# A change to a kernel

A Trainium2 kernel in raw Bass. Each change is traced through the code before it is run; then its result is given, and at the end why.

## The inputs

From the reference program:

~~~python
D_MODEL = 1024
BATCH = 1
SEQ = 256
DEPTH = 1
N_BRANCH = 4
BRANCH_W = D_MODEL // 2
DN_HEADS = 4
DN_DK = BRANCH_W // DN_HEADS
DN_DV = BRANCH_W // DN_HEADS
DN_CHUNK = 64
CONV_W = 4
GM_GROUPS = 4
GM_CH = BRANCH_W // GM_GROUPS
GM_CHUNK = 128
SW_HEADS = 8
SW_KV_HEADS = 2
SW_HD = BRANCH_W // SW_HEADS
SW_WINDOW = 128
SW_BLOCK = 128
MEM_LEN = 256
XM_HEADS = 4
XM_HD = BRANCH_W // XM_HEADS
EPS = 1e-6
NEG_INF = -1e30
IN_SPLITS = [
    3 * BRANCH_W,
    BRANCH_W,
    DN_HEADS,
    DN_HEADS,
    2 * BRANCH_W,
    BRANCH_W,
    SW_HEADS * SW_HD,
    SW_KV_HEADS * SW_HD,
    SW_KV_HEADS * SW_HD,
    BRANCH_W,
    XM_HEADS * XM_HD,
    BRANCH_W,
    N_BRANCH * D_MODEL,
]
D_IN = sum(IN_SPLITS)
DEPTH_2 = 2
N_MIXERS = 2
RMS_EPS = 1e-6
FFN_HIDDEN = 2816
Q_BLOCK = 128
NEG = -1e30
MLA_HEADS = 16
MLA_Q_LORA = 384
MLA_KV_LORA = 256
MLA_NOPE = 64
MLA_ROPE = 32
MLA_V = 64
ROPE_THETA = 10000.0
NSA_HEADS = 16
NSA_GROUPS = 4
NSA_QK = 64
NSA_V = 64
def setup_inputs(seed=0):
    out = dict(first_inputs(seed))
    for name, value in second_inputs(seed + 1).items():
        if name != "x":
            out[name + "_2"] = value
    return out
def setup_inputs(seed=0):
    import zlib
    import numpy as np
    out = dict(_drawn_inputs(seed))
    spreads = {}
    factors = {'norm_mem': 5.956,
     'sinks': 6.086,
     'ffn_norm_a_2': 8.0,
     'mix_norm_2': 8.0,
     'ffn_norm_b_2': 8.0,
     'final_norm_2': 32.648,
     'mla_q_norm_2': 8.0,
     'mla_kv_norm_2': 8.0,
     'nsa_cmp_pos_k_2': 22.44,
     'nsa_cmp_pos_v_2': 30.912,
     'rel_bias_2': 4.884}
    for name, (base, spread) in spreads.items():
        noise = np.random.default_rng([zlib.crc32(name.encode()), seed]).standard_normal(out[name].shape)
        drawn = base * np.exp(spread * noise) if base else spread * noise
        out[name] = __import__('jax').numpy.asarray(drawn.astype(out[name].dtype))
    for name, factor in factors.items():
        out[name] = (out[name] * factor).astype(out[name].dtype)
    return out
~~~

## The kernel

This version passes the check below. Parts that the changes do not touch are left out, as marked.

~~~python
import numpy as np
from contextlib import ExitStack
import concourse.bass as bass
from concourse import mybir
F32 = mybir.dt.float32
F32R = mybir.dt.float32r
ALU = mybir.AluOpType
ACT = mybir.ActivationFunctionType
AX = mybir.AxisListType
P = 128
S = 256
TT = S // P
D = 1024
KC = D // P
TW = 2048
CW = TW // KC
SLOTS = 3
EPS = 1e-6
# ... lines 19 to 22 left out
NBR = 4
DN_H = 4
SW_H, SW_KV, SW_D, SW_WIN = 8, 2, 64, 128
XM_H = 4
MLA_H, MLA_QL, MLA_KVL, MLA_N, MLA_R, MLA_V = 16, 384, 256, 64, 32, 64
# ... lines 28 to 30 left out
NCMP = (S - CMP_L) // CMP_ST + 1
BUCKETS = 32
PAIRS = TT * DN_H
def plan():
# ... lines 35 to 37 left out
    t += ["gmv0", "gmv1", "gmu0", "gmu1", "gmz0", "gmz1"]
    t += ["ba"] + [f"dn{j}" for j in range(6)] + ["dnz0", "dnz1"]
    for n in range(NBR):
        for half in range(2):
# ... lines 42 to 48 stand in the diff
    t += [f"nsao{j}" for j in range(4)]
    t += ffn_names(3)
    return t + ["pad"]
def ffn_names(f):
# ... lines 53 to 56 left out
PLAN = plan()
USED = {"ba": KC * P, "ng": KC * P, "uq0": 1536, "uq1": 1536, "uq2": 1536, "uq3": 1536}
TILE = {n: i for i, n in enumerate(PLAN)}
NT = len(PLAN)
PLAIN = [n for n in PLAN if n[0] not in "fu" and n[:4] != "gate" and n != "pad"]
UNIT = {n: i for i, n in enumerate(PLAIN)}
# ... lines 63 to 170 left out
    last = np.concatenate([win_m[:, 512:640], np.zeros((D, 64), np.float32), rope, rope[:, 16:],
                           rope[:, :16]], axis=1)
# ... lines 173 to 177 left out
    kv = wukv.reshape(MLA_KVL, MLA_H, 2, 64)
# ... lines 179 to 213 left out
def build(nc, A, out):
    ctx = ExitStack()
    with ctx:
# ... lines 217 to 224 left out
        xs = sb("xs", [P, TT, D])
        nt = sb("nt", [P, 2, KC, S], F32R)
        nth, ntl = nt[:, 0], nt[:, 1]
# ... lines 228 to 231 left out
        SCR = 14336
        with nc.sbuf_tensor("scr_a", [P, 2048], F32), nc.sbuf_tensor("nt_y", [P, 2, KC, S], F32R) as nt_y, \
                nc.sbuf_tensor("scr_b", [P, 3072], F32), nc.sbuf_tensor("nt_m", [P, 2, KC, S], F32R) as nt_m:
            pass
        scr = sb("scr", [P, SCR])
        with nc.sbuf_tensor("yth", [P, NBR, 4, S], F32R) as yth, \
                nc.sbuf_tensor("ytl", [P, NBR, 4, S], F32R) as ytl:
# ... lines 239 to 241 left out
        late = sb("late", [P, 7168])
        ps = [ctx.enter_context(nc.psum_tensor(f"ps{i}", [P, 512], F32)) for i in range(4)]
# ... lines 244 to 247 left out
        def carve(memory, sizes, base=0):
            got, at = {}, base
            for name, size in sizes:
                got[name] = memory[:, at:at + size]
                at += size
            assert at <= memory.shape[1], (at, sizes)
            return got
        def c_(name, w):
            return con[:, CON[name]:CON[name] + w]
        ident, upto, before, ones = (c_(n, P) for n in ("ident", "upto", "before", "ones"))
        causal, window = c_("causal", 256), c_("window", 256)
        used_small = [0]
        def tiny(w):
            used_small[0] += w
            assert used_small[0] <= 1000
            return small[:, used_small[0] - w:used_small[0]]
        def r3(ap, a):
            return ap.rearrange("p (a b) -> p a b", a=a)
        def vcol(name, c):
            return vec[:, VEC[name] + c:VEC[name] + c + 1]
# ... lines 268 to 270 left out
        at_s = [at_buf["s"][:, 0:512], at_buf["s"][:, 512:1024], xs[:, 0, 0:512]]
# ... lines 272 to 274 left out
        gm = carve(scr, [("u", 1024), ("z", 1024), ("v", 1024), ("w", 512), ("wt", 512), ("sq", 1024)], 2048)
        dn = carve(scr, [("cin", 3108), ("cact", 3072), ("tok", 3072), ("kb", 1024), ("rw", 512),
                         ("kt", 1024), ("qt", 1024), ("qgt", 512), ("kd", 512)])
# ... lines 278 to 284 stand in the diff
        ns["kw"] = scr[:, ns_xk_at:ns_xk_at + 2048]
        nl = carve(late, [("w1", 4096), ("y", 2048), ("vc", 1024)])
        nt_ = carve(late, [("hot", 512), ("tbl", 16), ("line", 512)], 4096)
        sems = {}
        def s_(name):
            if name not in sems:
                sems[name] = ctx.enter_context(nc.semaphore(name))
            return sems[name]
        raw_here = [s_(f"raw_here{i}") for i in range(SLOTS)]
        w_high, w_low, w_used = s_("w_high"), s_("w_low"), s_("w_used")
        bank_done = [s_("bank_done0"), s_("bank_done1")]
# ... lines 296 to 299 left out
        def split_high(act, t, i=None):
            act.wait_ge(raw_here[t % SLOTS], val(16 * (t // SLOTS + 1), by(i, 16)))
            if t >= SLOTS:
                act.wait_ge(w_used, val(t - SLOTS + 1, by(i, SLOTS)))
            n = TW if i is not None else USED.get(PLAN[t], TW)
            nc.scalar.activation(high[t % SLOTS][:, 0:n], raw[t % SLOTS][:, 0:n], ACT.Copy).then_inc(w_high, 1)
        def split_low(dve, t, i=None):
            dve.wait_ge(w_high, val(t + 1, by(i, SLOTS)))
            n = TW if i is not None else USED.get(PLAN[t], TW)
            nc.vector.tensor_tensor(low[t % SLOTS][:, 0:n], raw[t % SLOTS][:, 0:n],
                                    high[t % SLOTS][:, 0:n].bitcast(F32), ALU.subtract).then_inc(w_low, 1)
        def plain_free(name):
            return UNIT[name] // 2
        def bank_of(name):
            return 4 + UNIT[name] % 2
        class Chain:
            def __init__(self, eng, name):
                self.eng, self.sem, self.n = eng, s_(name), 0
            def mark(self, ins):
                ins.then_inc(self.sem, 1)
                self.n += 1
            def link(self, ins):
                self.mark(ins)
                self.eng.wait_ge(self.sem, self.n)
            def join(self):
                self.eng.wait_ge(self.sem, self.n)
        as3 = lambda ap, n: ap.rearrange("p (t c) -> p t c", t=n)
        NTM, NTY = (nt_m[:, 0], nt_m[:, 1]), (nt_y[:, 0], nt_y[:, 1])
        TURNS = {
            "mem": (xs, 8, "mem", nth, ntl), "pre": (xs, 8, "pre", nth, ntl),
# ... lines 330 to 337 stand in the diff
        }
        turn_at, n_ = {}, 0
        for name, spec in TURNS.items():
            turn_at[name] = n_
            n_ += (spec[1] + 1) // 2
        turned, turn_high, turn_low = s_("turned"), s_("turn_high"), s_("turn_low")
# ... lines 344 to 346 left out
        def pe_turn(pe, name, waits={}):
            src = TURNS[name][0]
            for b, count, chunks in turn_banks(name):
                if b in waits:
                    pe.wait_ge(*waits[b])
                for c in chunks:
                    for t in range(TT):
                        at = 256 * (c - 2 * b) + P * t
                        last = nc.tensor.transpose(ps[b][:, at:at + P], src[:, t, P * c:P * c + P], ident)
                last.then_inc(turned, 1)
        def act_turn(act, name):
            _, _, gain, high_, _ = TURNS[name]
            for b, count, chunks in turn_banks(name):
                act.wait_ge(turned, count)
                if gain is None:
                    n = len(chunks)
                    last = nc.scalar.activation(high_[:, 2 * b:2 * b + n, :], r3(ps[b][:, 0:256 * n], n), ACT.Copy)
                else:
                    for c in chunks:
                        at = 256 * (c - 2 * b)
                        last = nc.scalar.activation(high_[:, c, :], ps[b][:, at:at + 256], ACT.Copy,
                                                    scale=vcol(gain, c))
                last.then_inc(turn_high, 1)
        def dve_turn(dve, name):
            _, _, gain, high_, low_ = TURNS[name]
            for b, count, chunks in turn_banks(name):
                dve.wait_ge(turn_high, count)
                if gain is None:
                    n = len(chunks)
                    last = nc.vector.tensor_tensor(low_[:, 2 * b:2 * b + n, :], r3(ps[b][:, 0:256 * n], n),
                                                   high_[:, 2 * b:2 * b + n, :].bitcast(F32), ALU.subtract)
                else:
                    for c in chunks:
                        at = 256 * (c - 2 * b)
                        last = nc.vector.scalar_tensor_tensor(
                            out=low_[:, c, :], in0=ps[b][:, at:at + 256], scalar=vcol(gain, c),
                            in1=high_[:, c, :].bitcast(F32), op0=ALU.mult, op1=ALU.subtract)
                last.then_inc(turn_low, 1)
        def turn_done(name):
            return turn_at[name] + len(turn_banks(name))
# ... lines 387 to 390 left out
        PARTS = 4
        def updated(name, part=PARTS - 1):
            return PARTS * UPDATES.index(name) + part + 1
# ... lines 394 to 401 stand in the diff
        norm_rs = {n: tiny(TT) for n in NORMS}
        half_rs = {n: tiny(TT) for n in LATE}
        power = tiny(16)
# ... lines 405 to 409 left out
        def act_norm(act, name):
            src = norm_src.get(name, x)
            for t in range(TT):
                if name == "mem":
                    act.wait_ge(mem_here[t], 16)
                if name == "pre":
                    act.wait_ge(x_here, 16)
                if name in NORM_OF:
                    act.wait_ge(x_ready, updated(NORM_OF[name], 2 + t if by_rows(name) else PARTS - 1))
                nc.scalar.activation(xs[:, t, :], src[:, t, :], ACT.Square,
                                     accum_out=norm_ss[name][:, t:t + 1]).then_inc(norm_sum, 1)
# ... lines 421 to 429 left out
        def root_here(eng, name, t=TT - 1):
            eng.wait_ge(norm_root, TT * NORMS.index(name) + t + 1)
        def dve_norm(dve, name, gain=None):
            src = norm_src.get(name, x)
            for t in range(TT):
                root_here(dve, name, t)
                root = norm_rs[name][:, t:t + 1]
                if gain is None:
                    ins = nc.vector.tensor_scalar(xs[:, t, :], src[:, t, :], root, None, ALU.mult)
                else:
                    ins = nc.vector.scalar_tensor_tensor(out=xs[:, t, :], in0=src[:, t, :], scalar=root, in1=gain,
                                                         op0=ALU.mult, op1=ALU.mult)
                ins.then_inc(norm_scaled, 1)
        def pe_norm(pe, name):
            n = SCALED.index(name)
            for t in range(TT):
                pe.wait_ge(norm_scaled, TT * n + t + 1)
                for b, _, chunks in turn_banks(name):
                    for c in chunks:
                        at = 256 * (c - 2 * b) + P * t
# ... lines 450 to 456 stand in the diff
        root_row = scr[:, SCR - 256:SCR]
        def late_bank(name, c):
            bank = ps[((6, 7, 0, 2) if by_rows(name) else (0, 1, 2, 3))[c // 2]]
            return bank[:, S * (c % 2):S * (c % 2) + S]
        def late_at(name, chunk):
            return KC * LATE.index(name) + chunk + 1
        def pair_at(name, chunk):
            return PARTS * LATE.index(name) + chunk // 2 + 1
        def pe_late_turn(pe, name, t, chunks, part):
            pe.wait_ge(x_ready, updated(NORM_OF[name], part))
            for c in chunks:
                ins = nc.tensor.transpose(late_bank(name, c)[:, P * t:P * t + P], x[:, t, P * c:P * c + P], ident)
                if t == TT - 1 and c % 2:
                    ins.then_inc(late_turned, 1)
# ... lines 471 to 473 left out
        def act_late_turn(act, name, chunks):
            for c in chunks:
                if c % 2 == 0:
                    act.wait_ge(late_turned, pair_at(name, c))
                ins = nc.scalar.activation(nth[:, c, :], late_bank(name, c), ACT.Copy, scale=vcol(LATE_GAIN[name], c))
                if c % 2:
                    ins.then_inc(late_high, 1)
        def dve_late_turn(dve, name, chunks):
            for c in chunks:
                dve.wait_ge(late_high, pair_at(name, c))
                nc.vector.scalar_tensor_tensor(out=ntl[:, c, :], in0=late_bank(name, c), scalar=vcol(LATE_GAIN[name], c),
                                               in1=nth[:, c, :].bitcast(F32), op0=ALU.mult,
# ... lines 486 to 492 stand in the diff
            nc.gpsimd.tensor_scalar(half_rs[name], norm_rs[name], 0.5, 1.0, ALU.mult, ALU.mult)
            for t in range(TT):
# ... lines 495 to 512 stand in the diff
            nc.tensor.matmul(out_, stat[0], mov[1], start=False, stop=False, skip_group_check=True)
            return nc.tensor.matmul(out_, stat[1], mov[0], start=False, stop=last, skip_group_check=True)
        def slot(t, k, w):
            return [h[t % SLOTS][:, 0:k * w].rearrange("p (k w) -> p k w", k=k) for h in (high, low)]
        def weights_here(pe, t, i=None):
            pe.wait_ge(w_low, val(t + 1, by(i, SLOTS)))
        def turned_chunk(pe, name, k):
# ... lines 520 to 522 left out
            elif name is not None and k % 2 == 0:
                pe.wait_ge(turn_low, turn_at[name] + k // 2 + 1)
        def by_feature(out_, wt, col, act_, ks, k0=0, pe=None, after=None):
            for k in range(ks):
                turned_chunk(pe, after, k)
                last = split_product(out_, [w[:, k, col:col + P] for w in wt],
                                     [a[:, k0 + k, :] for a in act_], k == 0, k == ks - 1)
            return last
# ... lines 531 to 538 left out
        def by_token(out_, wt, col, n, act_, ks, t, k0=0, pe=None, after=None):
            for k in range(ks):
                turned_chunk(pe, after, k)
                last = split_product(out_, [a[:, k0 + k, P * t:P * t + P] for a in act_],
                                     [w[:, k, col:col + n] for w in wt], k == 0, k == ks - 1)
            return last
        NT_ = (nth, ntl)
        def pe_plain(pe, name, kind, after=None, acts=NT_):
            t, out_ = TILE[name], ps[bank_of(name)]
            weights_here(pe, t)
            if UNIT[name] >= 2:
                pe.wait_ge(bank_done[UNIT[name] % 2], plain_free(name))
            if kind == "F":
                for j in range(2):
                    last = by_feature(out_[:, S * j:S * j + S], slot(t, KC, CW), P * j, acts, KC, 0, pe,
                                      None if j else after)
            elif kind == "T":
                for j in range(TT):
                    last = by_token(out_[:, CW * j:CW * j + CW], slot(t, KC, CW), 0, CW, acts, KC, j, 0, pe,
                                    None if j else after)
            elif kind == "FT":
                by_feature(out_[:, 0:S], slot(t, KC, CW), 0, NT_, KC)
                for j in range(TT):
                    last = by_token(out_[:, S + P * j:S + P * j + P], slot(t, KC, CW), P, P, NT_, KC, j)
            elif kind == "TF":
                for j in range(TT):
                    by_token(out_[:, P * j:P * j + P], slot(t, KC, CW), 0, P, NT_, KC, j, 0, pe,
                             None if j else after)
                last = by_feature(out_[:, S:2 * S], slot(t, KC, CW), P, NT_, KC)
            else:
                last = by_feature(out_[:, 0:S], slot(t, KC, P), 0, NT_, KC)
            last.then_inc(w_used, 1)
        def pe_half(pe, name, kind, j):
            t, out_ = TILE[name], ps[bank_of(name)]
            if j == 0:
                weights_here(pe, t)
                pe.wait_ge(bank_done[UNIT[name] % 2], plain_free(name))
            if kind == "F":
                last = by_feature(out_[:, S * j:S * j + S], slot(t, KC, CW), P * j, NT_, KC)
            else:
# ... lines 579 to 584 stand in the diff
        def bank_read(name, ins):
            ins.then_inc(bank_done[UNIT[name] % 2], 1)
        def wait_bank(eng, name):
            eng.wait_ge(bank_done[UNIT[name] % 2], UNIT[name] // 2 + 1)
# ... lines 589 to 595 left out
        for h in range(SW_H):
            kv = h // (SW_H // SW_KV)
            UNITS.append(dict(q=sw["q"][:, S * (h // 2):S * (h // 2) + S], k=padded(sw["k"], kv, h % 2),
                              v=[r3(sw["v"], TT)[:, t, 64 * kv:64 * kv + 64] for t in range(TT)],
                              d=64, causal=True, mask=window, scale=SW_D ** -0.5))
# ... lines 601 to 613 stand in the diff
        at_scored, at_max, at_exp, at_turned, at_out, at_read = (
            s_(n) for n in ("at_scored", "at_max", "at_exp", "at_turned", "at_out", "at_read"))
        at_copied = [s_("at_copied0"), s_("at_copied1")]
        RING = 6
        at_mx, at_nm, at_sum, at_inv, at_sinkexp = ([tiny(TT) for _ in range(RING)] for _ in range(5))
# ... lines 619 to 627 left out
        def pe_y(pe, name, c):
            src, b = TURNS[name][0], c // 2
            if c == 4:
                pe.wait_ge(turn_low, y_turned(name, 0))
# ... lines 632 to 717 left out
        def copy_probs(eng, a):
# ... lines 719 to 724 left out
            else:
                ins = nc.scalar.activation(at_p[1][:, 0:w], ps[3][:, 0:w], ACT.Copy)
            ins.then_inc(at_copied[a % 2], 1)
        def act_units(act, first, n, lead, sinks=False, y=None):
            for a in range(first, first + n + 2):
# ... lines 730 to 733 left out
                if a < first + n:
# ... lines 735 to 739 left out
                        act.wait_ge(at_read, a - RING + 1)
                    src = at_s[b] if u["causal"] else ps[a % 2]
                    if sinks:
                        nc.scalar.activation(at_sinkexp[r], at_nm[r], ACT.Exp,
# ... lines 744 to 750 stand in the diff
                if y and off == 0 and b >= 0:
                    act_y(act, y, b)
            if y:
                act_y(act, y, 3)
        def dve_units(dve, ch, first, n, evac, lead, sinks=False, y=None):
            for a in range(first, first + n + 4):
                if a == first + 2:
                    lead()
                if a < first + n:
# ... lines 760 to 769 left out
                    else:
                        for t in (1, 0):
                            ch.mark(nc.vector.tensor_reduce(at_mx[r][:, t:t + 1], ps[a % 2][:, cols_of(u, t)],
                                                            AX.X, ALU.max))
                    ch.join()
# ... lines 775 to 780 stand in the diff
                if first <= a - 4:
                    b, r = a % 2, (a - 4) % RING
                    dve.wait_ge(at_exp, a - 3)
                    if sinks:
# ... lines 785 to 795 left out
        def rep(ap, n):
            return ap.unsqueeze(1).broadcast_to([ap.shape[0], n, ap.shape[1]])
# ... lines 798 to 801 left out
        def act_step(act, name):
            if TILE[name] + 2 < NT:
                split_high(act, TILE[name] + 2)
        def dve_step(dve, name):
            if TILE[name] + 2 < NT:
                split_low(dve, TILE[name] + 2)
# ... lines 808 to 832 left out
        pair = lambda ap, n: ap[:, P * n:P * n + P]
# ... lines 834 to 872 left out
        QUARTERS = [(tt, half) for half in range(2) for tt in range(TT)]
        def pe_ffn(pe, f, follow=None):
# ... lines 875 to 973 left out
        def act_ffn(act, f, follow=None):
# ... lines 975 to 1034 left out
        def dve_ffn(dve, f, follow=None):
# ... lines 1036 to 1156 left out
        def merge_split_low(dve, t, i):
            dve.wait_ge(w_high, val(t + 1, by(i, 6)))
            nc.vector.tensor_tensor(low[t % SLOTS][:], raw[t % SLOTS][:], high[t % SLOTS][:].bitcast(F32),
                                    ALU.subtract).then_inc(w_low, 1)
        def dve_merge_branch(dve, n, i=None):
            for half in range(2):
# ... lines 1163 to 1167 left out
                dve.wait_ge(w_used, val(t + 3, by(i, 6)))
                for b in range(2):
# ... lines 1170 to 1175 left out
                        .then_inc(mg_mul, 1)
                    dve.wait_ge(mg_mul, val(q + 1, by(i, 4)))
                    if n == 0 and i is None:
                        ins = nc.vector.tensor_copy(mg["m"][:, c], mg["prod"][:, c])
# ... lines 1180 to 1196 stand in the diff
        (ns_w1, ns_tbl, ns_line, ns_linec, ns_lined, ns_bias, ns_hid, ns_hc, ns_kc, ns_kcd, ns_vc,
         ns_vcd, ns_cs, ns_cm, ns_ce, ns_posed, ns_ct, ns_ctc, ns_co, ns_cy, ns_zero, ns_pos, ns_pos0, ns_gt) = (
            s_("ns_" + n) for n in ("w1", "tbl", "line", "linec", "lined", "bias", "hid", "hc", "kc",
                                    "kcd", "vc", "vcd", "cs", "cm", "ce", "posed", "ct", "ctc", "co", "cy", "zero",
# ... lines 1201 to 1251 left out
        def _(pool):
# ... lines 1253 to 1262 left out
            nc.gpsimd.tensor_scalar(gm_ms, gm_ss, 1.0 / BW, EPS, ALU.mult, ALU.add).then_inc(gm_mean, 1)
            pool.wait_ge(gm_mean, 1)
            nc.gpsimd.tensor_tensor(gm_rs, gm_ms, power[:, 0:TT], ALU.pow).then_inc(gm_root, 1)
# ... lines 1266 to 1268 left out
            nc.gpsimd.tensor_scalar(d_ms, d_ss, 1.0, EPS, ALU.mult, ALU.add).then_inc(dn_mean, 1)
            pool.wait_ge(dn_mean, 1)
            nc.gpsimd.tensor_tensor(d_rs, d_ms, power, ALU.pow).then_inc(dn_root, 1)
            pool.wait_ge(dn_osum, 1)
            nc.gpsimd.tensor_scalar(d_om, d_os, 1.0 / P, EPS, ALU.mult, ALU.add).then_inc(dn_omean, 1)
            pool.wait_ge(dn_omean, 1)
            nc.gpsimd.tensor_tensor(d_or, d_om, power[:, 0:PAIRS], ALU.pow).then_inc(dn_oroot, 1)
            pool.wait_ge(turn_low, turn_done("ya"))
            pool.dma_start(mg["post"], A["post"]).then_inc(mg_post, 16)
            pool.wait_ge(norm_sum, TT * (NORMS.index("post") + 1))
            nc.gpsimd.tensor_scalar(norm_ms["post"], norm_ss["post"], 1.0 / D, EPS, ALU.mult, ALU.add)\
                .then_inc(norm_mean, TT)
            pool.wait_ge(norm_mean, TT * (NORMS.index("post") + 1))
# ... lines 1282 to 1293 stand in the diff
            pool.dma_start(w2s[:, :, :], A["w2"]).then_inc(ns_w1, 16)
            pool.dma_start(poss[:, :, :], A["pos"]).then_inc(ns_w1, 16)
            pool.dma_start(nt_["hot"][0:BIAS_ROWS, :], A["hot"]).then_inc(ns_tbl, 16)
            pool.dma_start(nt_["tbl"][0:BIAS_ROWS, :], A["bucket_bias"]).then_inc(ns_tbl, 16)
            nc.gpsimd.memset(ns["ks"], 0.0).then_inc(zeroed, 1)
# ... lines 1299 to 1321 left out
        def _(act):
# ... lines 1323 to 1431 left out
            nc.scalar.activation(d_wt, ps[2][:, :], ACT.Copy).then_inc(dn_wc, 1)
            act.wait_ge(dn_o0, 2)
            nc.scalar.activation(d_S, ps[6][:, :], ACT.Copy).then_inc(dn_sc, 1)
# ... lines 1435 to 1443 left out
            for j in range(4):
# ... lines 1445 to 1447 left out
                for t in range(TT):
                    last = nc.scalar.activation(xs[:, t, CW * j:CW * j + CW], o[:, t, :], ACT.Square,
                                                accum_out=post_ss[:, 4 * t + j:4 * t + j + 1])
# ... lines 1451 to 1482 stand in the diff
                nc.scalar.activation(mk_[0:64, 4 * b:4 * b + 4:2, :], r3(ps[4 + b][0:64, :], 2), ACT.Copy)\
                    .then_inc(ml_ka, 1)
            act.wait_ge(ml_v, 1)
            nc.scalar.activation(as3(ml["v"], TT)[:, 0, 0:512], ps[2][:, :], ACT.Copy).then_inc(ml_va, 1)
            def act_v():
                act_step(act, "uv")
                act.wait_ge(ml_v, 3)
                nc.scalar.activation(as3(ml["v"], TT)[:, 1, 0:512], ps[4][:, :], ACT.Copy).then_inc(ml_va, 1)
# ... lines 1491 to 1528 left out
        def _(dve):
# ... lines 1530 to 1596 left out
            nc.vector.tensor_tensor(gm["sq"], gm["sq"], gm["u"], ALU.mult).then_inc(gm_y, 1)
            dve.wait_ge(gm_high, 1)
            nc.vector.tensor_tensor(ytl[:, 1], r3(gm["sq"], 4), yth[:, 1].bitcast(F32), ALU.subtract)\
# ... lines 1600 to 1664 left out
            nc.vector.tensor_tensor(r3(dn["kd"], 4), tok[:, 0, 4:8, :], bc(d_ekd[:, 0:4], P), ALU.mult)
# ... lines 1666 to 1743 left out
            for j in range(4):
# ... lines 1745 to 1747 left out
                if j == 3:
                    nc.vector.tensor_reduce(norm_ss["post"], r3(post_ss, TT), AX.X, ALU.add).then_inc(norm_sum, TT)
# ... lines 1750 to 1755 left out
            for j in range(PARTS):
                c = slice(CW * j, CW * j + CW)
                for t in range(TT):
                    last = nc.vector.scalar_tensor_tensor(out=x[:, t, c], in0=as3(mg["o"], TT)[:, t, c],
                                                          scalar=norm_rs["post"][:, t:t + 1], in1=x[:, t, c],
                                                          op0=ALU.mult, op1=ALU.add)
                last.then_inc(x_ready, 1)
# ... lines 1763 to 1787 stand in the diff
                    uq_here(dve, j, b)
                    if j + b:
# ... lines 1790 to 1795 stand in the diff
                nc.vector.tensor_copy(mk_[0:64, 4 * b + 1:4 * b + 4:2, :], r3(ps[4 + b][64:128, :], 2))\
                    .then_inc(ml_kd, 1)
            dve.wait_ge(ml_v, 2)
            nc.vector.tensor_copy(as3(ml["v"], TT)[:, 0, 512:1024], ps[3][:, :]).then_inc(ml_vd, 1)
            def dve_v():
                dve_step(dve, "uv")
                dve.wait_ge(w_used, TILE["uv"] + 1)
                nc.vector.tensor_copy(as3(ml["v"], TT)[:, 1, 512:1024], ps[5][:, :]).then_inc(ml_vd, 1)
# ... lines 1804 to 1908 left out
        def _(pe):
# ... lines 1910 to 2032 left out
                last = nc.tensor.matmul(pair(ps[6], h), pair(dn["kd"], h), pair(d_u, h), start=True, stop=True)
# ... lines 2034 to 2040 left out
            for h in range(DN_H):
                nc.tensor.matmul(pair(ps[0], h), pair(dn["qgt"], h), pair(d_S, h), start=True, stop=False,
                                 skip_group_check=True)
                last = nc.tensor.matmul(pair(ps[0], h), pair(d_A, 4 + h), pair(d_vn, h), start=False, stop=True,
                                        skip_group_check=True)
# ... lines 2046 to 2051 left out
            pe.wait_ge(turn_low, turn_done("ya"))
# ... lines 2053 to 2057 left out
                    pe_merge_gates(pe, 1, half, i)
                    pe_merge_up(pe, 1, half, i)
            pe.wait_ge(mg_sig, 4 * NBR)
            for j in range(4):
# ... lines 2062 to 2104 stand in the diff
                pe.wait_ge(ml_va, 1)
                pe.wait_ge(ml_vd, 1)
            def v_here():
                pe.wait_ge(ml_va, 2)
                pe.wait_ge(ml_vd, 2)
# ... lines 2110 to 2196 left out
~~~

## The check

Each version is built for the chip and then run in the instruction-level simulator with its race detector on. The run must end, and the outputs must be finite and agree with the reference within bounds. A version can fail by a data race, a semaphore race, a deadlock, NaN or inf, wrong values, a read of memory that it has not written, or a refusal by the build. The simulator fills memory that was never written with NaN and refuses most reads of bytes that still belong to an earlier tile.

## Change 1, to the kernel above

~~~diff
--- before.py
+++ after.py
@@ -42,7 +42,7 @@
             t += [f"gate{n}{half}0", f"gate{n}{half}1", f"up{n}{half}"]
     t += [f"out{j}" for j in range(4)]
     t += ffn_names(0)
-    t += ["mlain2", "mlain0", "mlain1"] + [f"uq{j}" for j in range(4)] + ["uk", "uv"]
+    t += ["mlain0", "mlain1", "mlain2"] + [f"uq{j}" for j in range(4)] + ["uk", "uv"]
     t += [f"mlao{j}" for j in range(4)]
     t += ffn_names(1) + ffn_names(2)
     t += ["nkc", "nvc", "nq0", "ng", "nq1", "nq2", "nq3", "nks", "nvs", "nkw", "nvw"]
@@ -278,7 +278,11 @@
         mg = carve(scr, [("sg", 2048), ("prod", 2048), ("m", 2048), ("o", 2048), ("post", 1024)])
         ff = carve(scr, [("sg", 512), ("h", 512), ("g", 512), ("u", 512)])
         ml = carve(scr, [("buf", 2048), ("q", 4096), ("k", 4096), ("v", 2048), ("y", 2048)])
-        mlc = carve(late, [("c", 1280), ("rot", 512), ("kr", 512)])
+        mlc = carve(late, [("rot", 512), ("kr", 512)], 1280)
+        mls = carve(late, [("kv", 512), ("kvn", 512), ("diag", 512)], 4352)
+        mlb = carve(scr, [("sq", 1280), ("rows", 512)])
+        ch_ = yth.rearrange("p n k s -> p (n k) s")[:, 4:9]
+        cl_ = ytl.rearrange("p n k s -> p (n k) s")[:, 0:5]
         ns = carve(scr, [("buf", 2048), ("q", 2048), ("ks", 2048), ("vs", 512), ("vw", 512), ("xk", 1280),
                          ("xv", 1280), ("bias", 4096)])
         ns_xk_at = 2048 + 2048 + 2048 + 512 + 512
@@ -330,8 +334,6 @@
             "ym": (as3(xm["y"], TT), 4, None, yth[:, 3], ytl[:, 3]),
             "yc": (as3(sw["y"], TT), 4, None, yth[:, 2], ytl[:, 2]),
             "ya": (as3(dn["kt"], TT), 4, None, yth[:, 0], ytl[:, 0]),
-            "mx0": (xs, 8, "mx0", nth, ntl),
-            "mlc": (as3(mlc["c"], TT), 5, "qn", nth, ntl),
             "mly": (as3(ml["y"], TT), 8, None) + NTY,
             "mx1": (xs, 8, "mx1", nth, ntl),
             "nsy": (as3(nl["y"], TT), 8, None) + NTY,
@@ -394,8 +396,9 @@
         def by_rows(name):
             return NORM_OF[name].startswith("ffn")
         NORMS = ["mem", "pre", "post", "f0", "mx0", "f1", "f2", "mx1", "f3", "final"]
-        SCALED = ["mem", "pre", "mx0", "mx1", "final"]
-        LATE = ["f0", "f1", "f2", "f3"]
+        SCALED = ["mem", "pre", "mx1", "final"]
+        LATE = ["f0", "mx0", "f1", "f2", "f3"]
+        SPREAD = ["f0", "f1", "f2", "f3"]
         norm_src = {"mem": scr[:, 0:TT * D].rearrange("p (t c) -> p t c", t=TT)}
         norm_ss = {n: tiny(TT) for n in NORMS}
         norm_ms = {n: tiny(TT) for n in NORMS}
@@ -450,7 +453,7 @@
                         last = nc.tensor.transpose(ps[b][:, at:at + P], xs[:, t, P * c:P * c + P], ident)
                     if t == TT - 1:
                         last.then_inc(turned, 1)
-        LATE_GAIN = {"f0": "fa0", "f1": "fb0", "f2": "fa1", "f3": "fb1"}
+        LATE_GAIN = {"f0": "fa0", "mx0": "mx0", "f1": "fb0", "f2": "fa1", "f3": "fb1"}
         late_turned, late_high, late_low, late_diag, late_spread, late_root = (
             s_("late_" + n) for n in ("turned", "high", "low", "diag", "spread", "root"))
         diag = scr[:, SCR - 512:SCR - 256].rearrange("p (t c) -> p t c", t=TT)
@@ -486,7 +489,7 @@
                                                op1=ALU.subtract).then_inc(late_low, 1)
         def pool_late_root(pool, name):
             pool_norm(pool, name)
-            n = LATE.index(name)
+            n = SPREAD.index(name)
             root_here(pool, name)
             if n:
                 pool.wait_ge(late_spread, n)
@@ -495,18 +498,18 @@
                 nc.gpsimd.tensor_scalar(diag[:, t, :], ident, norm_rs[name][:, t:t + 1], 1.0, ALU.mult, ALU.mult)\
                     .then_inc(late_diag, 1)
         def pe_late_root(pe, name):
-            n = LATE.index(name)
+            n = SPREAD.index(name)
             pe.wait_ge(late_diag, TT * (n + 1))
             pe.wait_ge(late_low, late_at(name, KC - 1))
             for t in range(TT):
                 last = nc.tensor.matmul(ps[0][:, P * t:P * t + P], ones, diag[:, t, :], start=True, stop=True)
             last.then_inc(late_spread, 1)
         def act_late_root(act, name):
-            n = LATE.index(name)
+            n = SPREAD.index(name)
             act.wait_ge(late_spread, n + 1)
             nc.scalar.activation(root_row[:, :], ps[0][:, 0:S], ACT.Copy).then_inc(late_root, 1)
         def root_row_here(eng, name):
-            eng.wait_ge(late_root, LATE.index(name) + 1)
+            eng.wait_ge(late_root, SPREAD.index(name) + 1)
         root_two = root_row[:, :].unsqueeze(1).broadcast_to([P, 2, S])
         def split_product(out_, stat, mov, first, last):
             nc.tensor.matmul(out_, stat[0], mov[0], start=first, stop=False, skip_group_check=True)
@@ -579,6 +582,32 @@
                 last = by_token(out_[:, CW * j:CW * j + CW], slot(t, KC, CW), 0, CW, NT_, KC, j)
             if j:
                 last.then_inc(w_used, 1)
+        def pe_first_feature(pe, name, norm):
+            t, out_ = TILE[name], ps[bank_of(name)]
+            w = slot(t, KC, CW)
+            weights_here(pe, t)
+            pe.wait_ge(bank_done[UNIT[name] % 2], plain_free(name))
+            def with_high(j, ks):
+                for k in ks:
+                    pe.wait_ge(late_high, pair_at(norm, k))
+                    for h in range(2):
+                        nc.tensor.matmul(out_[:, S * j:S * j + S], w[1 - h][:, k, P * j:P * j + P], nth[:, k, :],
+                                         start=j + k + h == 0, stop=False, skip_group_check=True)
+            def with_low(j, ks):
+                for k in ks:
+                    pe.wait_ge(late_low, late_at(norm, k))
+                    last = nc.tensor.matmul(out_[:, S * j:S * j + S], w[0][:, k, P * j:P * j + P], ntl[:, k, :],
+                                            start=False, stop=k == KC - 1, skip_group_check=True)
+                return last
+            with_high(0, range(4))
+            pe_late_turn(pe, norm, 1, range(4, KC), 3)
+            with_high(1, range(4))
+            with_low(0, range(4))
+            with_low(1, range(4))
+            with_high(0, range(4, KC))
+            with_high(1, range(4, KC))
+            with_low(0, range(4, KC))
+            with_low(1, range(4, KC)).then_inc(w_used, 1)
         def read_bank(eng, name):
             eng.wait_ge(w_used, TILE[name] + 1)
             return ps[bank_of(name)]
@@ -601,13 +630,14 @@
         for h in range(MLA_H):
             UNITS.append(dict(q=r3(ml["q"], MLA_H)[0:96, h, :], k=r3(ml["k"], MLA_H)[0:96, h, :],
                               v=[r3(ml["v"], TT)[:, t, 64 * h:64 * h + 64] for t in range(TT)],
-                              d=64, causal=True, mask=causal, scale=(MLA_N + MLA_R) ** -0.5))
+                              d=64, causal=True, mask=causal, scale=None))
         for kk, vv in (("ks", "vs"), ("kw", "vw")):
             for h in range(NSA_H):
                 g = h // NSA_R
                 UNITS.append(dict(q=ns["q"][:, S * (h // 2):S * (h // 2) + S], k=padded(ns[kk], g, h % 2),
                                   v=[r3(ns[vv], TT)[:, t, 64 * g:64 * g + 64] for t in range(TT)],
                                   d=64, causal=True, mask=r3(ns["bias"], NSA_H)[:, h, ::-1], scale=NSA_D ** -0.5))
+        q_scale, q_negscale = tiny(TT), tiny(TT)
         XM0, SW0 = 0, XM_H
         MLA0 = SW0 + SW_H
         NSA0 = MLA0 + MLA_H
@@ -744,7 +774,8 @@
                                              bias=row[:, ROW["sink"] + a - first:ROW["sink"] + a - first + 1])
                     for t in (1, 0):
                         c = cols_of(u, t)
-                        last = nc.scalar.activation(at_s[b][:, c], src[:, c], ACT.Exp, scale=u["scale"],
+                        scale = q_scale[:, t:t + 1] if u["scale"] is None else u["scale"]
+                        last = nc.scalar.activation(at_s[b][:, c], src[:, c], ACT.Exp, scale=scale,
                                                     bias=at_nm[r][:, t:t + 1], accum_out=at_sum[r][:, t:t + 1])
                     last.then_inc(at_exp, 1)
                 b, off = divmod(a - (first + n - 2 * KC) - 9, 4)
@@ -775,6 +806,8 @@
                     if sinks:
                         ins = nc.vector.tensor_scalar(at_nm[r], at_mx[r], -u["scale"],
                                                       neg_sink[:, a - first:a - first + 1], ALU.mult, ALU.min)
+                    elif u["scale"] is None:
+                        ins = nc.vector.tensor_tensor(at_nm[r], at_mx[r], q_negscale, ALU.mult)
                     else:
                         ins = nc.vector.tensor_scalar(at_nm[r], at_mx[r], -u["scale"], None, ALU.mult)
                     ins.then_inc(at_max, 1)
@@ -1180,17 +1213,19 @@
                     else:
                         ins = nc.vector.tensor_tensor(mg["m"][:, c], mg["m"][:, c], mg["prod"][:, c], ALU.add)
                     ins.then_inc(mg_add, 1)
-        (ml_ss, ml_ms, ml_rs, ml_cs, ml_q, ml_qa, ml_qd, ml_ka, ml_kd, ml_va, ml_vd, ml_krd, ml_v) = (
-            s_("ml_" + n) for n in ("ss", "ms", "rs", "cs", "q", "qa", "qd", "ka", "kd", "va",
-                                    "vd", "krd", "v"))
+        (ml_chigh, ml_sum, ml_ms, ml_rs, ml_diag, ml_spread, ml_rows, ml_kvm, ml_kvhigh, ml_kvlow, ml_kr,
+         ml_krd, ml_q, ml_qa, ml_qd, ml_ka, ml_kd, ml_va, ml_vd, ml_v) = (
+            s_("ml_" + n) for n in ("chigh", "sum", "ms", "rs", "diag", "spread", "rows", "kvm", "kvhigh",
+                                    "kvlow", "kr", "krd", "q", "qa", "qd", "ka", "kd", "va", "vd", "v"))
         def uq_here(eng, j, b):
             if b:
                 eng.wait_ge(w_used, TILE[f"uq{j}"] + 1)
             else:
                 eng.wait_ge(ml_q, j + 1)
-        m_ss, m_ms, m_rs = tiny(4), tiny(4), tiny(4)
-        mc = as3(mlc["c"], TT)
-        MLC = [(t, c) for c in (slice(0, MLA_QL), slice(MLA_QL, MLA_QL + MLA_KVL)) for t in range(TT)]
+        m_e, m_ms, m_rs = tiny(TT), tiny(4), tiny(4)
+        m_sq, m_kv, m_kvn = r3(mlb["sq"], 5), r3(mls["kv"], 2), r3(mls["kvn"], 2)
+        m_diag, m_rows = r3(mls["diag"], 4), mlb["rows"]
+        MLA_SCALE = (MLA_N + MLA_R) ** -0.5
         mq, mk_ = r3(ml["q"], MLA_H), r3(ml["k"], MLA_H)
         mrot = mlc["rot"]
         rope_ = c_("rope", S)
@@ -1282,12 +1317,14 @@
             nc.gpsimd.tensor_tensor(norm_rs["post"], norm_ms["post"], power[:, 0:TT], ALU.pow).then_inc(norm_root, TT)
             pool_late_root(pool, "f0")
             pool_norm(pool, "mx0")
-            for n, w in enumerate((MLA_QL, MLA_KVL)):
-                c = slice(TT * n, TT * n + TT)
-                pool.wait_ge(ml_ss, TT * n + TT)
-                nc.gpsimd.tensor_scalar(m_ms[:, c], m_ss[:, c], 1.0 / w, EPS, ALU.mult, ALU.add).then_inc(ml_ms, 1)
-                pool.wait_ge(ml_ms, n + 1)
-                nc.gpsimd.tensor_tensor(m_rs[:, c], m_ms[:, c], power[:, 0:TT], ALU.pow).then_inc(ml_rs, 1)
+            pool.wait_ge(ml_ms, 2)
+            nc.gpsimd.tensor_tensor(m_rs, m_ms, power[:, 0:4], ALU.pow).then_inc(ml_rs, 1)
+            pool.wait_ge(ml_rs, 1)
+            for n, root in enumerate([norm_rs["mx0"][:, t:t + 1] for t in range(TT)]
+                                     + [m_rs[:, TT + t:TT + t + 1] for t in range(TT)]):
+                nc.gpsimd.tensor_scalar(m_diag[:, n, :], ident, root, 1.0, ALU.mult, ALU.mult).then_inc(ml_diag, 1)
+            pool.wait_ge(ml_kr, 1)
+            pool.dma_start(mk_[64:96, :, :], rep(mlc["kr"][64:96, S:2 * S], MLA_H)).then_inc(ml_krd, 16)
             pool_late_root(pool, "f1")
             pool.wait_ge(x_ready, updated("mla"))
             pool.dma_start(nl["w1"], A["w1"].rearrange("p m w -> p (m w)")).then_inc(ns_w1, 16)
@@ -1451,32 +1488,33 @@
                 last.then_inc(post_squared, 1)
             act_late_turn(act, "f0", range(KC))
             act_norm(act, "f0")
-            act_ffn(act, 0)
-            act_norm(act, "mx0")
-            act_turn(act, "mx0")
-            act_step(act, "mlain2")
-            for j in range(2):
+            act_ffn(act, 0, "mx0")
+            for j in range(3):
                 name = f"mlain{j}"
                 act_step(act, name)
-                bank_read(name, nc.scalar.activation(mc[:, :, CW * j:CW * j + CW], r3(read_bank(act, name), TT),
-                                                     ACT.Copy))
-            wait_bank(act, "mlain0")
-            wait_bank(act, "mlain1")
-            wait_bank(act, "mlain2")
-            for n, (t, c) in enumerate(MLC):
-                w = c.stop - c.start
-                nc.scalar.activation(xs[:, 0, 0:w] if n % 2 else xs[:, 1, 0:w], mc[:, t, c], ACT.Square,
-                                     accum_out=m_ss[:, n:n + 1]).then_inc(ml_ss, 1)
-                if n == 1:
-                    act.wait_ge(ml_ss, 2)
-            act_turn(act, "mlc")
+                bank = read_bank(act, name)
+                for c in (2 * j, 2 * j + 1):
+                    src = bank[:, S * (c % 2):S * (c % 2) + S]
+                    if c < 3:
+                        nc.scalar.activation(ch_[:, c, :], src, ACT.Copy, scale=vcol("qn", c))
+                    elif c < 5:
+                        nc.scalar.activation(m_kv[:, c - 3, :], src, ACT.Copy, scale=vcol("kvn", c - 3))
+                    if c < 5:
+                        last = nc.scalar.activation(m_sq[:, c, :], src, ACT.Square)
+                last.then_inc(ml_chigh, 1)
             for j in range(4):
                 act_step(act, f"uq{j}")
+                if j == 2:
+                    act.wait_ge(ml_kvm, 1)
+                    nc.scalar.activation(ch_[:, 3:5, :], m_kvn, ACT.Copy).then_inc(ml_kvhigh, 1)
                 for b in range(2):
                     uq_here(act, j, b)
                     h = 4 * j + 2 * b
                     nc.scalar.activation(mq[0:64, h:h + 2, :], r3(ps[2 * (j % 2) + b][0:64, :], 2), ACT.Copy)\
                         .then_inc(ml_qa, 1)
+                if j == 1:
+                    act.wait_ge(ml_spread, 1)
+                    nc.scalar.activation(m_rows, ps[7][:, :], ACT.Copy).then_inc(ml_rows, 1)
             act_step(act, "uk")
             act.wait_ge(w_used, TILE["uk"] + 1)
             for b in range(4):
@@ -1763,25 +1801,25 @@
                 if j:
                     dve_late_turn(dve, "f0", (j - 1,))
             dve_late_turn(dve, "f0", range(3, KC))
-            dve_ffn(dve, 0)
-            dve_norm(dve, "mx0")
-            dve_turn(dve, "mx0")
+            dve_ffn(dve, 0, "mx0")
             def rotate(bank, n, dst):
                 a = mrot[:, 0:n * S]
                 ch.link(nc.vector.tensor_tensor(r3(a, n)[64:128], r3(bank, n)[64:128], rep(rope_[64:128], n),
                                                 ALU.mult))
                 return nc.vector.tensor_tensor(dst, r3(a, n)[64:96], r3(a, n)[96:128], ALU.add)
+            for j in range(2):
+                name = f"mlain{j}"
+                dve_step(dve, name)
+                dve.wait_ge(ml_chigh, j + 1)
+                for c in range(2 * j, min(2 * j + 2, 3)):
+                    src = ps[bank_of(name)][:, S * (c % 2):S * (c % 2) + S]
+                    last = nc.vector.scalar_tensor_tensor(out=cl_[:, c, :], in0=src, scalar=vcol("qn", c),
+                                                          in1=ch_[:, c, :].bitcast(F32), op0=ALU.mult,
+                                                          op1=ALU.subtract)
+                bank_read(name, last)
             dve_step(dve, "mlain2")
-            bank = read_bank(dve, "mlain2")
-            ch.link(rotate(bank[:, S:2 * S], 1, r3(mlc["kr"][64:96, 0:S], 1)))
-            bank_read("mlain2", nc.vector.tensor_copy(mc[:, :, 2 * CW:2 * CW + P], r3(bank[:, 0:S], TT)))
-            dve_step(dve, "mlain0")
-            nc.vector.tensor_copy(mk_[64:96, :, :], rep(mlc["kr"][64:96, 0:S], MLA_H)).then_inc(ml_krd, 1)
-            dve_step(dve, "mlain1")
-            for n, (t, c) in enumerate(MLC):
-                dve.wait_ge(ml_rs, n // TT + 1)
-                nc.vector.tensor_scalar(mc[:, t, c], mc[:, t, c], m_rs[:, n:n + 1], None, ALU.mult).then_inc(ml_cs, 1)
-            dve_turn(dve, "mlc")
+            dve.wait_ge(ml_chigh, 3)
+            bank_read("mlain2", rotate(ps[bank_of("mlain2")][:, S:2 * S], 1, r3(mlc["kr"][64:96, 0:S], 1)))
             for j in range(4):
                 dve_step(dve, f"uq{j}")
                 for b in range(2):
@@ -1790,6 +1828,26 @@
                         dve.wait_ge(ml_qd, 2 * j + b)
                     h = 4 * j + 2 * b
                     rotate(ps[2 * (j % 2) + b], 2, mq[64:96, h:h + 2, :]).then_inc(ml_qd, 1)
+                    if j + b == 0:
+                        root_here(dve, "mx0")
+                        ch.link(nc.vector.tensor_scalar(m_e, norm_ms["mx0"], EPS, None, ALU.mult))
+                        dve.wait_ge(ml_sum, 1)
+                        for n, width in enumerate((MLA_QL, MLA_KVL)):
+                            c = slice(TT * n, TT * n + TT)
+                            nc.vector.scalar_tensor_tensor(out=m_ms[:, c], in0=ps[6][:, c], scalar=1.0 / width,
+                                                           in1=m_e, op0=ALU.mult, op1=ALU.add).then_inc(ml_ms, 1)
+                if j == 1:
+                    dve.wait_ge(ml_rows, 1)
+                    nc.vector.tensor_tensor(m_kvn, m_kv, rep(m_rows[:, S:2 * S], 2), ALU.mult).then_inc(ml_kvm, 1)
+                    nc.vector.tensor_tensor(mlc["kr"][64:96, S:2 * S], mlc["kr"][64:96, 0:S], m_rows[64:96, 0:S],
+                                            ALU.mult).then_inc(ml_kr, 1)
+                    dve.wait_ge(ml_rs, 1)
+                    ch.mark(nc.vector.tensor_scalar(q_scale, m_rs[:, 0:TT], MLA_SCALE, None, ALU.mult))
+                    ch.link(nc.vector.tensor_scalar(q_negscale, m_rs[:, 0:TT], -MLA_SCALE, None, ALU.mult))
+                if j == 2:
+                    dve.wait_ge(ml_kvhigh, 1)
+                    nc.vector.tensor_tensor(cl_[:, 3:5, :], m_kvn, ch_[:, 3:5, :].bitcast(F32), ALU.subtract)\
+                        .then_inc(ml_kvlow, 1)
             dve_step(dve, "uk")
             dve.wait_ge(w_used, TILE["uk"] + 1)
             for b in range(4):
@@ -2062,43 +2120,58 @@
                 pe_plain(pe, f"out{j}", "T", {a: (mg_low, n) for a, _, n in MERGED} if j == 0 else None, NTM)
             for part in range(PARTS - 1):
                 pe_late_turn_both(pe, "f0", part)
-            pe_ffn(pe, 0)
-            pe_norm(pe, "mx0")
-            pe_plain(pe, "mlain2", "TF", "mx0")
-            pe_plain(pe, "mlain0", "T")
-            pe_plain(pe, "mlain1", "T")
-            pe_turn(pe, "mlc", {0: (ml_cs, TT), 1: (ml_cs, 2 * TT)})
+            pe_ffn(pe, 0, "mx0")
+            pe_first_feature(pe, "mlain0", "mx0")
+            pe_plain(pe, "mlain1", "F")
+            pe_plain(pe, "mlain2", "F")
+            wait_bank(pe, "mlain0")
+            wait_bank(pe, "mlain1")
+            C_ = (ch_, cl_)
             for j in range(4):
                 t = TILE[f"uq{j}"]
                 weights_here(pe, t)
-                if j == 1:
-                    pe.wait_ge(turn_low, turn_done("mlc"))
                 for b in range(2):
                     if j >= 2:
                         pe.wait_ge(ml_qa, 2 * (j - 2) + b + 1)
                         pe.wait_ge(ml_qd, 2 * (j - 2) + b + 1)
                     for c in range(2):
                         last = by_feature(ps[2 * (j % 2) + b][:, S * c:S * c + S], slot(t, 3, 512), P * (2 * b + c),
-                                          NT_, 3, 0, pe, None if j + b + c else "mlc")
+                                          C_, 3)
                     last.then_inc(w_used if b else ml_q, 1)
-            for name in ("mlain2", "mlain0", "mlain1"):
-                wait_bank(pe, name)
+                    if j + b == 0:
+                        pe.wait_ge(ml_chigh, 3)
+                        for n, chunks in enumerate((range(3), range(3, 5))):
+                            for tt in range(TT):
+                                for c in chunks:
+                                    at = TT * n + tt
+                                    last = nc.tensor.matmul(ps[6][:, at:at + 1], m_sq[:, c, P * tt:P * tt + P],
+                                                            ones[:, 0:1], start=c == chunks[0], stop=c == chunks[-1])
+                        last.then_inc(ml_sum, 1)
+                if j == 1:
+                    pe.wait_ge(ml_diag, 4)
+                    for n in range(4):
+                        last = nc.tensor.matmul(pair(ps[7], n), ones, m_diag[:, n, :], start=True, stop=True)
+                    last.then_inc(ml_spread, 1)
+            wait_bank(pe, "mlain2")
+            pe.wait_ge(ml_ms, 2)
+            pe.wait_ge(ml_rows, 1)
+            pe.wait_ge(ml_kvlow, 1)
             t = TILE["uk"]
             weights_here(pe, t)
             for c in range(8):
-                last = by_feature(ps[4 + c // 2][:, S * (c % 2):S * (c % 2) + S], slot(t, 2, D), P * c, NT_, 2, 3)
+                last = by_feature(ps[4 + c // 2][:, S * (c % 2):S * (c % 2) + S], slot(t, 2, D), P * c, C_, 2, 3)
             last.then_inc(w_used, 1)
             t = TILE["uv"]
             weights_here(pe, t)
             pe.wait_ge(ml_qa, 8)
             pe.wait_ge(ml_qd, 8)
             def v_part(n, bank):
-                return by_token(bank[:, :], slot(TILE["uv"], 2, D), 512 * (n % 2), 512, NT_, 2, n // 2, 3)
+                return by_token(bank[:, :], slot(TILE["uv"], 2, D), 512 * (n % 2), 512, C_, 2, n // 2, 3)
             v_part(0, ps[2]).then_inc(ml_v, 1)
             v_part(1, ps[3]).then_inc(ml_v, 1)
             pe.wait_ge(ml_ka, 4)
             pe.wait_ge(ml_kd, 4)
-            pe.wait_ge(ml_krd, 1)
+            pe.wait_ge(ml_krd, 16)
             def rest_of_v():
                 v_part(2, ps[4]).then_inc(ml_v, 1)
                 v_part(3, ps[5]).then_inc(w_used, 1)
~~~

### Trace

1. Hunks in order.
- PLAN: mlain order becomes 0, 1, 2.
- Carves: `mlc` is rot 1280..1792 and kr 1792..2304 of `late`. `mls` is 4352..5888. `mlb` is scr 0..1792. `ch_` is yth chunks 4..8, `cl_` is ytl chunks 0..4.
- TURNS loses mx0 and mlc. SCALED loses mx0, LATE gains it, and SPREAD serves the root rows.
- `pe_first_feature` is new: interleaved products in one bank.
- MLA units take `scale=None`, with `q_scale` and `q_negscale` as [P,2].
- The ml_ semaphores are renewed. Pool makes four diagonals and a DMA into `mk_[64:96]`.
- ACT: squares, `ch_`, `m_kv`, `m_rows`. DVE: `cl_`, rotation, `m_e`, `m_ms`, `m_kvn`, kr. PE: sums in ps[6], spread in ps[7].

2. Space. yth and ytl are 4096 floats each; `late` is 7168 = 8192 - 1024. If `late` starts 1024 floats into yth, then `ch_` (yth 1024..2304) is late 0..1280, rot follows at 1280, `cl_` is late 3072..4352, and `mls` starts at 4352. The numbers fit without overlap; the lines that place `late` are left out. `mlb` ends at 1792, below ml q at 2048.

3. Mathematics. With x unscaled, c' = c·sqrt(ms), so c/sqrt(mean c² + eps) = c'/sqrt(mean c'² + eps·ms). `m_e` is EPS·`norm_ms["mx0"]`, added to ps[6]/width: right. Squares are taken before the gain: right. Chunks 0..2 are q (384) and 3..4 are kv (256). kr gets only the x root, from rows 0:S (diagonals 0 and 1); kv gets rows S:2S (diagonals 2 and 3). The query factor multiplies the exponent scale and the maximum per query row. Values agree.

4. `pe_first_feature` bits. `start=j + k + h == 0` holds once, for j=0, k=0, h=0. That clears the bank; columns S:2S have clear bits, so j=1, k=0, h=0 overwrites. All others add. Three products per k and j (low·high, high·high, high·low) match `split_product`. Does the middle `pe_late_turn` collide? By its name mx0 follows ffn0; then `by_rows` gives banks 6, 7, 0, 2, not 4 or 5. The `NORM_OF` entry is not printed.

5. Counters. LATE index of mx0 is 1: `late_low` 9..16, `late_high` 5..8. f1 moves to index 2. SPREAD keeps f1 at 1, so `late_spread` and `late_diag` stay consistent. Whether `act_ffn(act, 0, "mx0")` runs the norm sum and the last chunks is left out.

6. Bank hand-over. mlain0 and mlain2 share a bank. ACT reads it, increments `ml_chigh`; DVE waits `ml_chigh` j+1, reads, then `bank_read`. mlain2 waits `plain_free`. For j=1 DVE covers only c=2, so `last` is set. For mlain2, ACT finishes c=4 before DVE rotates. No two engines meet in a bank.

7. uq cycle. PE waits banks mlain0 and mlain1, runs uq0 b=0, increments `ml_q`, waits `ml_chigh` 3, sums, increments `ml_sum`. DVE after its first rotation waits `ml_sum` 1, increments `ml_ms` to 2. Pool makes roots, `ml_diag` 4. PE after uq1 waits 4 and spreads; ACT after uq1 copies; DVE after uq1 reads `m_rows` and increments `ml_kvm`; ACT at j=2 waits it; DVE at j=2 waits `ml_kvhigh`. `act_step(uq2)` splits uk, needing uq1 used, which PE increments before its `ml_diag` wait. No cycle.

8. PSUM reuse. uk writes banks 4..7: PE waits banks mlain0, mlain1 and mlain2, `ml_ms` 2 for ps[6], `ml_rows` for ps[7]. ps[0] and ps[2] of uq0 follow the `late_low` waits. Closed.

9. Pool. norm_rs mx0 is read as a scalar after `ml_ms` 2, which DVE raised after `root_here(dve, "mx0")`: ordered. The DMA into `mk_[64:96]` waits `ml_kr`, writes partitions disjoint from 0:64, and PE waits `ml_krd` 16. The source repeats with step 0, which the Trainium skill's DMA page permits for a source. Its destination names each element once.

10. DVE scratch `mrot`. `rotate` writes it, links on `ch`, then adds from it. Removed: `ch.link(rotate(bank[:, S:2 * S], ...))`, which waited for the adding instruction. Added: `bank_read("mlain2", rotate(...))`, which increments but does not wait. The next rotation, j=0 b=0, multiplies into mrot[0:512], covering the 0:256 still being read. Is anything between them a wait on that add?
- `dve_step(dve, "uq0")` waits `w_high` for uq2. ACT gives it after raw data and `w_used` of mlain2, neither depending on the rotation.
- `uq_here` waits `ml_q` 1. PE raises it after `wait_bank` mlain0 and mlain1; `wait_bank(pe, "mlain2")` comes only after all uq.
- `if j + b: dve.wait_ge(ml_qd, 2 * j + b)` skips exactly j+b=0.

11. What is that `ml_qd` wait for? The multiply-to-multiply overlap is already closed by `ch.link`; the wait protects only the read by the previous add from the next multiply. All later rotations have it; the first lost its equivalent. The removed `if n == 1: act.wait_ge(ml_ss, 2)` likewise guarded same-engine scratch reuse. The Trainium skill's Vector page describes a start held until the pipe empties, but also says an instruction that is not held starts earlier, so the queue alone is not a stated order for completion. A `split_low` of 1536 elements lies between, so wrong values in practice are unlikely, but it adds no wait.

12. Other same-engine reads. kr[0:S] is read at j=1 after the `ml_qd` ≥ 1 wait of j=0 b=1, a later instruction in the queue. `m_e` is linked. `m_kvn` returns through `ml_kvm` and `ml_kvhigh`. `q_scale` is marked and then linked. m_sq is free for reuse after `ml_sum`.

13. Weighing. Values, counts and banks close on printed lines. The open place is the first `mrot` rewrite against the unwaited kr add, an unordered write after read on VectorE. Whether the detector counts an in-order queue as order here is the uncertainty; the existing `ml_qd` guards suggest that it does not. The forecast is a data race reported on `mrot`.

Verdict before the run: it fails with a data race (chance of passing: 45 in 100).

### Result

The version failed with a data race.

~~~text
RaceCondition: Single-core race (core 0)
WRITE(late) without proper synchronization with prior op READ(late) which is DVE instruction #494, but this WRITE is only synchronized with DVE instructions through #493.
Prior Instruction I-2638 : DVE TensorTensor wait:S[dve_chain]>=103 out=[dt.float32@late_set+460544:[[7168, 32], [1, 256]]] in=[dt.float32@late_set+460032:[[7168, 32], [1, 256]], dt.float32@late_set+689408:[[7168, 32], [1, 256]]] op=AluOpType.add  update:S[bank_done0]++1
Current Instruction I-2642 : DVE TensorTensor wait:S[ml_q]>=1 out=[dt.float32@late_set+460032:[[7168, 64], [1, 512]]] in=[dt.float32@ps0_set+32768:[[512, 64], [1, 512]], dt.float32@con_set+83074:[[1282, 64], [0, 2], [1, 256]]] op=AluOpType.mult  update:S[dve_chain]++1
~~~

## Trying a fix

Steps 10 and 11 found it. I-2638, the `kr` add that increments `bank_done0`, is DVE #494 and still reads `mrot` in `late`; I-2642, the first uq multiply, rewrites `mrot` synchronized only through #493. A DVE wait on that increment is missing.

~~~diff
--- before.py
+++ after.py
@@ -1821,4 +1821,5 @@
             dve.wait_ge(ml_chigh, 3)
             bank_read("mlain2", rotate(ps[bank_of("mlain2")][:, S:2 * S], 1, r3(mlc["kr"][64:96, 0:S], 1)))
+            wait_bank(dve, "mlain2")
             for j in range(4):
                 dve_step(dve, f"uq{j}")
~~~

The added `wait_bank` makes DVE wait for the add's own `bank_done0` increment before the uq multiply, so the read of `mrot` is finished. The increment comes from an instruction already issued, so no cycle arises, and no count changes. Later rotations keep their `ml_qd` waits. The remaining risk is a fault hidden behind this one, most likely in left-out code: the `mx0` parts of the ffn functions, or reuse of `scr` and `late`. Chance of passing: 72 in 100.

The patched version passed the check.

The pass confirms that the race on `mrot` is gone and that the check finds no further fault behind it; the patched version was not run on a chip. The added wait is a real ordering and cures the fault. It also stands in front of the uq2 split, which does not touch `mrot`. Placing the wait just before the first uq `rotate`, where `j + b` is 0, would order the same read and write without putting the split behind it; no run tested this.

## Why change 1 failed

The deciding rule comes from the simulator's message: VectorE queue order does not order a read before a later write to the same bytes; a wait or an explicit drain must. Before the change the outer `ch.link(...)` protected `mrot`.

A chip is likely unharmed. `dve_step(dve, "uq0")` puts uq2's split between the two. Its operands start in quadrant 0, after an add writing from partition 64, quadrant 2. By the Trainium skill's Vector page, whose rule for held instructions is a model and not a vendor statement, the split starts only when every earlier Vector instruction has finished. Message and page differ here.

The trace in hindsight. The forecast before the first run was right, with the right pair. Step 10 decided it by listing what VectorE waits on between the add and the next multiply; step 11 tied this to the skipped `ml_qd` wait. Step 8 is false in "ps[0] and ps[2] of uq0": `ps[2 * (j % 2) + b]` gives uq0 ps[0] and ps[1]; ps[2] belongs to uq1. Step 11 missed that the intervening split is held by its change of quadrant. The message settles step 13's doubt about queue order, and its row length of 7168 and offsets 1280 and 1792 confirm the carve. The start of `late` in step 2, the banks of mx0 in step 4 and `act_ffn` in step 5 rested on left-out lines; the patched version passed with all three unchanged.

To carry over. When a reordering replaces a chained link by an increment for another purpose, check that the same engine still waits for that last scratch read, or for a later compute instruction of its own queue, or drains, before the next rewrite, especially on a loop's first trip, where a guard such as `if j + b` skips the wait.
